# A change to a kernel

A Trainium2 kernel in raw Bass. Each change is traced through the code before it is run; then its result is given, and at the end why.

## The inputs

From the reference program:

~~~python
D_MODEL = 1024
BATCH = 1
SEQ = 512
DEPTH = 2
RET_WIDTH = D_MODEL // 2
RET_HEAD_DIM = 64
RET_HEADS = RET_WIDTH // RET_HEAD_DIM
DIFF_WIDTH = D_MODEL - RET_WIDTH
DIFF_HEAD_DIM = 64
DIFF_V_DIM = 2 * DIFF_HEAD_DIM
DIFF_HEADS = DIFF_WIDTH // DIFF_V_DIM
MIX_WIDTH = RET_WIDTH + DIFF_WIDTH
D_IN_PROJ = 4 * RET_WIDTH + 3 * DIFF_WIDTH
D_FF = -(-8 * D_MODEL // (3 * 256)) * 256
CHUNK = 128
Q_BLOCK = 128
EPS = 1e-6
CTX_LEN = 256
GRID_W = 64
N_MIXERS = 3
HEAD_DIM = 64
N_HEADS = D_MODEL // HEAD_DIM
N_KV_HEADS = max(1, N_HEADS // 4)
NA_WIN_H = 8
NA_WIN_W = 16
NA_QCOLS = 16
NA_KCOLS = NA_QCOLS + NA_WIN_W
SWA_RADIUS = 128
ROPE_THETA = 10000.0
D_FF_2 = ((8 * D_MODEL // 3 + 127) // 128) * 128
CONV_W = 3
RMS_EPS = 1e-6
NEG_INF = -1e30
N_LAYERS_NA = (DEPTH + N_MIXERS - 1) // N_MIXERS
N_LAYERS_SWA = (DEPTH + N_MIXERS - 2) // N_MIXERS
N_LAYERS_GA = (DEPTH + N_MIXERS - 3) // N_MIXERS
_drawn_inputs = setup_inputs
def setup_inputs(seed=0):
    out = dict(first_inputs(seed))
    for name, value in second_inputs(seed + 1).items():
        if name != "x":
            out[name + "_2"] = value
    return out
def setup_inputs(seed=0):
    import zlib
    import numpy as np
    out = dict(_drawn_inputs(seed))
    spreads = {}
    factors = {'ret_norm_g': 4.442,
     'dq_norm_g': 4.166,
     'dk_norm_g': 4.032,
     'lambda_q1': 2.861,
     'diff_norm_g': 3.921,
     'ffn_norm_g': 2.939,
     'ctx_2': 3.268,
     'b_mod_2': 3.475,
     'g_attn_2': 8.0,
     'g_ffn_2': 8.0,
     'na_g_q_2': 8.0,
     'na_g_k_2': 8.0,
     'na_rpb_2': 8.0,
     'swa_g_q_2': 8.0,
     'swa_g_k_2': 21.518,
     'swa_sink_2': 8.0,
     'ffn_conv_b_2': 8.0}
    for name, (base, spread) in spreads.items():
        noise = np.random.default_rng([zlib.crc32(name.encode()), seed]).standard_normal(out[name].shape)
        drawn = base * np.exp(spread * noise) if base else spread * noise
        out[name] = jnp.asarray(drawn.astype(out[name].dtype))
    for name, factor in factors.items():
        out[name] = (out[name] * factor).astype(out[name].dtype)
    return out
~~~

## The kernel

This version passes the check below. Parts that the changes do not touch are left out, as marked.

~~~python
from contextlib import ExitStack
import concourse.bass as bass
from concourse import mybir
import numpy as np
P = 128
D = 1024
KT = D // P
S = 512
C = 256
T2 = S + C
DEPTH = 2
HD = 64
D_FF = 2816
FT = D_FF // P
FH = FT // 2
# ... lines 16 to 21 left out
CTX_AT = S + 2
# ... lines 23 to 29 left out
def _small(name, width):
    SMALL[name] = (sum(w for _, w in SMALL.values()), width)
# ... lines 32 to 34 left out
    ("sink", 16), ("conv", DEPTH * 2 * FT * 4), ("g2_attn", DEPTH * KT * 2), ("g2_ffn", DEPTH * KT * 2),
    ("b_mod", DEPTH * 48 * 2),
):
    _small(_name, _width)
NSMALL = sum(w for _, w in SMALL.values())
IDENT, MEAN64, MEAN128, MEAN1024, ROT = range(5)
# ... lines 41 to 47 stand in the diff
def lo_part(ph, k):
    tiles = POOL_TILES[ph["kind"]]
    if k in tiles:
        return True, ph["h_pool0"] + tiles.index(k) + 1
    return False, ph["h_dve0"] + [t for t in range(KT) if t not in tiles].index(k) + 1
def schedule():
    phases, count = [], {"unit": 0, "norm": 0, "hn": 0, "glu": 0, "conv": 0, "h": 0, "h_pool": 0, "h_dve": 0}
    def add(kind, **kw):
        kw.update(kind=kind, **{k + "0": v for k, v in count.items()})
# ... lines 57 to 65 left out
    def proj(weight, first, units, T, tile0, func="copy"):
# ... lines 67 to 117 left out
    for ph, after in zip(phases, phases[1:]):
# ... lines 119 to 123 left out
    for n, ph in enumerate(phases):
# ... lines 125 to 133 left out
def segments(T, at=S):
    segs = [(0, 0, S, 0)]
    if T == T2:
        segs.append((S, at, C, 1))
    return segs
def _f_y(n):
    return 2 * (n + 1) if n < 4 else 8 + (n - 3)
def build(nc, d, out):
    phases = schedule()
    total_units = phases[-1]["unit0"]
    with ExitStack() as stack:
        def sem(name):
            return stack.enter_context(nc.semaphore(name))
# ... lines 147 to 156 left out
        def sb(name, shape, dt=F32):
            t = at(top[0], shape, dt, name)
            top[0] += nbytes(shape)
            return t
# ... lines 161 to 175 left out
        w_raw = [sb(f"w_raw{i}", [P, UNIT]) for i in range(2)]
        w_hi = [sb(f"w_hi{i}", [P, UNIT], F32R) for i in range(2)]
        w_lo = [sb(f"w_lo{i}", [P, UNIT], F32R) for i in range(2)]
        small = sb("small", [P, NSMALL])
        mats = sb("mats", [P, 5, P])
        mod = sb("mod", [P, DEPTH, 6, KT, 2])
        gs = sb("gs", [P, DEPTH, 2, KT, 2])
        mod_sum = sb("mod_sum", [P, 2])
        zero1 = sb("zero1", [P, 1])
        eps1 = sb("eps1", [P, 1])
# ... lines 186 to 191 stand in the diff
        top[0] += wide_size
        temp_at = top[0]
        temp_size = 4 * nbytes([P, 4 + ACTW])
        top[0] += temp_size
        assert top[0] <= nc.sbuf_usable_end, (top[0], nc.sbuf_usable_end)
        wide = Area(wide_at, wide_size)
        proj = wide("proj", [P, 24, T2])
        proj1 = at(wide_at, [P, 28, S], F32, "proj1")
        wide = Area(wide_at, wide_size)
        a_hi = wide("a_hi", [P, FH, ACTW], F32R)
        a_lo = wide("a_lo", [P, FH, ACTW], F32R)
        wide = Area(wide_at, wide_size)
# ... lines 204 to 210 stand in the diff
        wide = Area(wide_at + nbytes([P, 28, S]), wide_size - nbytes([P, 28, S]))
        mod_w = wide("mod_w", [P, D])
        mod_junk = wide("mod_junk", [P, D])
        silu_c = wide("silu_c", [P, 2, D])
        temp = Area(temp_at, temp_size)
        u_pad = [temp(f"u_pad{i}", [P, 4 + ACTW]) for i in range(2)]
        conv_y = [temp(f"conv_y{i}", [P, ACTW]) for i in range(2)]
        temp = Area(temp_at, temp_size)
        n_sq = [temp(f"n_sq{i}", [P, T2]) for i in range(2)]
# ... lines 220 to 226 stand in the diff
        f_r = [temp(f"f_r{i}", [P, S]) for i in range(2)]
        temp = Area(temp_at, temp_size)
        r_dpos, r_dneg = temp("r_dpos", [P, STRIP]), temp("r_dneg", [P, STRIP])
        temp = Area(temp_at, temp_size)
        glu_g = temp("glu_g", [P, S])
        glu_a = temp("glu_a", [P, S])
# ... lines 233 to 257 left out
        s_band = area("s_band", [P, 9 * P])
        s_nsink = area("s_nsink", [P, 16])
        wide = Area(wide_at + nbytes([P, 12, T2]), wide_size - nbytes([P, 12, T2]))
        s_cos, s_sin = wide("s_cos", [P, S]), wide("s_sin", [P, S])
        s_t1, s_t2 = ([wide(f"s_t{n}{i}", [P, S]) for i in range(2)] for n in (1, 2))
# ... lines 263 to 268 stand in the diff
        ready = sem("ready")
        w_loaded = [sem(f"w_loaded{i}") for i in range(2)]
        w_hi_ready = sem("w_hi_ready")
        w_lo_ready = sem("w_lo_ready")
        mm_done = sem("mm_done")
        acc_free = sem("acc_free")
        mod_loaded, mod_step, mod_kept = sem("mod_loaded"), sem("mod_step"), sem("mod_kept")
# ... lines 276 to 288 stand in the diff
        f_sq_ready, f_sum, f_std, f_recip = sem("f_sq_ready"), sem("f_sum"), sem("f_std"), sem("f_recip")
        f_y_ready = sem("f_y_ready")
        tab = {k: sem("tab_" + k) for k in ("retention", "diff", "na", "swa", "rope")}
        sems = {}
        for k, stage in (("r", "retention"), ("d", "diff"), ("n", "neighbour")):
            sems[k] = {n: sem(f"{stage}_{n}") for n in (
                "staged_act", "staged_dve", "v_turned", "v_kept", "scored", "biased", "negmax",
                "exped", "recip", "probs", "turned", "kept", "summed", "evacuated", "bias", "mask_arg")}
        s_scored, s_biased, s_exped, s_recip = sem("s_scored"), sem("s_biased"), sem("s_exped"), sem("s_recip")
        s_probs, s_turned, s_kept, s_values = sem("s_probs"), sem("s_turned"), sem("s_kept"), sem("s_values")
        s_taken, s_v_turned, s_v_kept, s_sunk = sem("s_taken"), sem("s_v_turned"), sem("s_v_kept"), sem("s_sunk")
        rope_mm, rope_a, rope_b, rope_out = sem("rope_mm"), sem("rope_a"), sem("rope_b"), sem("rope_out")
        rpb_loaded, ctx_in = sem("rpb_loaded"), sem("ctx_in")
        stored = sem("stored")
        block = stack.enter_context(nc.Block())
        def begin(eng, names, others=()):
# ... lines 305 to 316 left out
        def pairs(eng, ph, body, peel=False):
            begin_, end = ph.get("pairs", (0, ph["units"] // 2))
            if begin_ == 0 and (ph["unit0"] == 0 or peel):
                body(0, ph["unit0"] == 0)
                begin_ = 1
            if end - begin_ == 1:
                body(begin_, False)
            elif end > begin_:
                with eng.Fori(begin_, end) as i:
                    body(i, False)
# ... lines 327 to 332 left out
        def mat(i):
            return mats[:, i, :]
        N_INPUTS = 16 * 2
        @block.sync
        def _(sp):
            sp.wait_ge(x_in[2], 16)
            def weights(ph):
                u0 = ph["unit0"]
                def body(i, first):
# ... lines 342 to 354 left out
            for ph in ahead(phases):
                if ph["kind"] == "proj" and ph["func"] == "silu":
                    sp.wait_ge(hn_out, ph["hn0"])
                    sp.dma_start(r_dpos[:], d["dist"][0]).then_inc(tab["retention"], 16)
                    sp.dma_start(r_dneg[:], d["dist"][1]).then_inc(tab["retention"], 16)
                if ph.get("weight") == "swa_qkv" and ph["first"] == 8:
                    sp.wait_ge(n_xn_ready, KT * ph["norm0"])
# ... lines 362 to 387 left out
        def _(pool):
            def split(ph):
                u0, cols = ph["unit0"], ph["K"] * P
                def body(i, first):
# ... lines 392 to 396 left out
            def na_bias(ph):
                q = sems["n"]
                pool.wait_ge(tab["na"], 16)
                def tables(j, first):
                    pool.wait_ge(rpb_loaded, j * 16 + 16)
                    for hd in range(2):
                        if not first:
                            pool.wait_ge(q["biased"], BEGUN + j * 12 + (6 * hd + 4 - 12))
                        for kind, off in enumerate((16, 8, 0)):
                            strip = n_rpb[:, hd, :].rearrange("p (r u) -> p r u", u=48)
                            pool.tensor_tensor(
# ... lines 408 to 410 left out
                                ALU.add).then_inc(q["bias"], 1)
# ... lines 412 to 414 left out
            def rope(ph):
                pool.wait_ge(tab["rope"], 32)
                for n in range(ROPE_TILES):
                    pool.wait_ge(hn_out, ph["hn0"] - ROPE_TILES + n + 1)
                    if n >= 2:
                        pool.wait_ge(rope_out, n - 1)
                    pool.tensor_tensor(s_t2[n % 2][:], proj[:, n, 0:S], s_cos[:], ALU.mult).then_inc(rope_b, 1)
            def lo_tiles(ph, source, T):
                for k in POOL_TILES[ph["kind"]]:
                    pool.wait_ge(h_hi_ready, 8 * ph["h0"] + k + 1)
# ... lines 425 to 432 left out
                    lo_tiles(ph, lambda k: n_xn[k % 4][:, 0:ph["T"]], ph["T"])
# ... lines 434 to 436 left out
                    lo_tiles(ph, lambda k: proj[:, k, 0:ph["T"]], ph["T"])
# ... lines 438 to 440 left out
        def _(pe):
            def tile_ready(ph, k):
                if ph["K"] == FH:
                    pe.wait_ge(a_lo_ready, BEGUN + ph["glu0"] + ph["conv0"] - FH + k + 1)
                elif ph["fresh"]:
                    wait_lo(pe, ph["fresh"], k)
            def unit(ph, i, par, first, beside=None):
                u0, K = ph["unit0"], ph["K"]
                hidden = ph["K"] == FH
                hi, lo = (h_hi, h_lo) if not hidden else (b_hi, b_lo) if u0 < MOD_UNITS else (a_hi, a_lo)
                segs = segments(ph["T"], CTX_AT if hidden else S)
                pe.wait_ge(w_lo_ready, i * 2 + (u0 + par + 1))
                if not first:
                    pe.wait_ge(acc_free, i * 2 + (u0 + par - 1))
                for k in range(K):
                    if isinstance(i, int) and i + par == 0:
                        tile_ready(ph, k)
                    for w, r, begin, end in ((w_hi, hi, k == 0, False), (w_hi, lo, False, False),
                                             (w_lo, hi, False, k == K - 1)):
                        for to, frm, n, _ in segs:
                            last = pe.matmul(acc[par][:, to:to + n], w[par][:, k * P:k * P + P],
                                             r[:, k, frm:frm + n], start=begin, stop=end)
                    if k == K - 1:
                        last.then_inc(mm_done, 1)
                    if beside is not None:
                        beside(K * par + k)
            def rotate(ph, n):
                pe.wait_ge(hn_out, ph["hn0"] - ROPE_TILES + n + 1)
# ... lines 469 to 521 stand in the diff
                pe.wait_ge(acc_free, ph["unit0"])
                with pe.Fori(0, 4) as j:
                    pe.wait_ge(q["staged_act"], j * 1 + (5 * l + 1))
                    pe.wait_ge(q["staged_dve"], j * 2 + (10 * l + 2))
                    def turn_v():
                        for t in range(4):
                            last = pe.transpose(bank(0)[:, t * P:t * P + P], r_v[:, t * P:t * P + P], mat(IDENT))
# ... lines 529 to 627 left out
            def na(ph):
                q = sems["n"]
                with pe.Fori(0, 8) as j:
# ... lines 631 to 667 left out
                    def values(t):
# ... lines 669 to 672 left out
                        if b < 4:
                            o = bank(2 + 4 * hd)[:, b * P:b * P + P]
                            tiles = [KEY_COL[b] // 8, KEY_COL[b] // 8 + 2, 7, 8]
                        else:
                            o = bank(3 + 4 * hd)[:, (b - 4) * P:(b - 3) * P]
                            tiles = [7, 8]
# ... lines 679 to 692 left out
            def swa(ph):
# ... lines 694 to 720 left out
                def turn(s):
# ... lines 722 to 726 left out
                    for hd in range(2):
                        for c in range(5 if 0 < s % 4 < 3 else 4):
                            at_ = (5 * hd + c) * P
                            last = pe.transpose(ps[:, at_:at_ + P], s_s[s % 3][:, hd, c * P:c * P + P], mat(IDENT))
                    last.then_inc(s_turned, 1)
                def values(s):
# ... lines 733 to 736 left out
                    tiles = list(range(max(b - 1, 0), min(b + 2, 4))) + [4, 5]
# ... lines 738 to 754 left out
            for ph in phases:
# ... lines 756 to 764 left out
                elif kind == "retention":
                    pe.wait_ge(hn_out, ph["hn0"])
# ... lines 767 to 771 left out
                elif kind == "na":
                    pe.wait_ge(hn_out, ph["hn0"])
# ... lines 774 to 777 left out
        def _(act):
            begin(act, ("kept",))
            for q in range(4):
                act.dma_start(xT[:, 2 * q:2 * q + 2, 0:S], d["x"][:, 2 * q:2 * q + 2, :]).then_inc(x_in[q], 16)
                if q == 0:
                    act.dma_start(mats[:], d["mats"]).then_inc(constants_in, 16)
# ... lines 784 to 786 left out
            def row(ap):
                return ap.rearrange("p (a n) -> p a n", a=1)
            def hi_part(par, loads, K):
                act.wait_ge(w_loaded[par], loads)
                act.activation(w_hi[par][:, 0:K * P], w_raw[par][:, 0:K * P], ACT.Copy).then_inc(w_hi_ready, 1)
# ... lines 792 to 798 left out
            def units_of(ph, body, peel=0):
# ... lines 800 to 802 left out
                def pair(i, K):
                    def split(par):
                        if K is not None:
                            hi_part(par, i * 16 + (8 * u0 + 32), K)
                    body(i, split)
# ... lines 808 to 815 left out
            def resid(ph):
                T, n0 = ph["norm_T"], ph["norm0"]
                if T == T2:
                    act.wait_ge(ctx_in, 16)
                def body(i, split):
                    for par in range(2):
                        act.wait_ge(mm_done, i * 2 + (ph["unit0"] + par + 1))
                        split(par)
                        if T is not None:
                            act.wait_ge(acc_free, i * 2 + (ph["unit0"] + par + 1))
                            if not (isinstance(i, int) and i == 0):
                                act.wait_ge(n_added, i * 2 + (KT * (n0 - 1) + par))
# ... lines 828 to 830 left out
            def norm(ph):
                n0, T = ph["norm0"], ph["T"]
                if n0 == 0:
                    for k in range(KT):
                        act.wait_ge(x_in[k // 2], 16)
                        if k >= 2:
                            act.wait_ge(n_sum, k - 1)
                        act.activation(n_sq[k % 2][:, 0:T], xT[:, k, 0:T], ACT.Square).then_inc(n_sq_ready, 1)
                    for par in range(2):
                        hi_part(par, 16, KT)
                else:
                    act.activation(stats[:, 20:21], eps1[:], ACT.Sqrt).then_inc(table_in, 1)
# ... lines 843 to 849 stand in the diff
                        act.activation(h_hi[:, k, 0:T], n_xn[k % 4][:, 0:T], ACT.Copy).then_inc(h_hi_ready, 1)
                        continue
                    for to, _, w, c in segments(T):
                        shift = mod[:, ph["layer"], 0 if ph["which"] == "attn" else 3, k, c:c + 1]
                        last = act.activation(h_hi[:, k, to:to + w], n_xn[k % 4][:, to:to + w], ACT.Identity,
                                              bias=shift)
                    last.then_inc(h_hi_ready, 1)
            def take_out(ph):
                def body(i, split):
                    for par in range(2):
                        act.wait_ge(mm_done, i * 2 + (ph["unit0"] + par + 1))
                        dst = proj1 if ph["T"] == S and ph["weight"] == "w_in" else proj
                        if ph["weight"] == "na_qkv":
                            act.activation(by_columns(proj[:, bass.ds(i * 2 + (ph["tile0"] + par), 1), 0:S]),
                                           from_rows(acc[par][:, 0:S]), ACT.Copy)
                            act.activation(proj[:, bass.ds(i * 2 + (ph["tile0"] + par), 1), S:T2],
                                           row(acc[par][:, S:T2]), ACT.Copy).then_inc(acc_free, 1)
                            split(par)
                            continue
                        act.activation(dst[:, bass.ds(i * 2 + (ph["tile0"] + par), 1), 0:ph["T"]],
                                       row(acc[par][:, 0:ph["T"]]),
                                       ACT.Silu if ph["func"] == "silu" else ACT.Copy).then_inc(acc_free, 1)
                        split(par)
                units_of(ph, body)
            def head_norm(ph):
                T, h0 = ph["T"], ph["hn0"]
                dst = proj1 if ph["weight"] == "w_in" else proj
                def square(i, par):
                    act.wait_ge(acc_free, i * 2 + (ph["unit0"] + par + 1))
                    act.activation(row(hn_sq[par][:, 0:T]), dst[:, bass.ds(i * 2 + (ph["tile0"] + par), 1), 0:T],
# ... lines 880 to 890 stand in the diff
                        split(par)
                        square(i, par)
                        if par:
                            root(i, 0)
                        elif not (isinstance(i, int) and i == 0):
                            root(i - 1, 1)
                units_of(ph, body, peel=1 if h0 else 2)
                root(ph["units"] // 2 - 1, 1)
            def glu(ph):
                act.wait_ge(acc_free, ph["unit0"])
                def body(f, split):
# ... lines 902 to 907 left out
                    act.activation(b_hi[:, dyn(f), :], row(glu_a[:]), ACT.Copy).then_inc(glu_hi, 1)
                units_of(ph, body)
            def conv(ph):
                n0, T = ph["conv0"], ph["T"]
                W = ACTW if T == T2 else S
                act.wait_ge(acc_free, ph["unit0"])
                def body(f, split):
                    for par in range(2):
                        act.wait_ge(mm_done, f * 2 + (ph["unit0"] + par + 1))
                        split(par)
                        act.wait_ge(conv_step, BEGUN + f * 7 + 7 * n0)
# ... lines 919 to 921 left out
                    act.wait_ge(conv_step, BEGUN + f * 7 + (7 * n0 + 6))
                    act.activation(conv_y[1][:, 0:W], conv_y[1][:, 0:W], ACT.Silu).then_inc(conv_gate, 1)
                    act.wait_ge(conv_step, BEGUN + f * 7 + (7 * n0 + 7))
                    act.activation(a_hi[:, dyn(f), 0:W], row(conv_y[0][:, 0:W]), ACT.Copy).then_inc(conv_hi, 1)
                units_of(ph, body)
            def retention(ph):
                q, l = sems["r"], ph["layer"]
                def stage(j, scored):
                    act.wait_ge(q["scored"], scored)
                    act.activation(row(r_q[:]), proj1[:, bass.ds(j + 8, 1), :], ACT.Copy).then_inc(q["staged_act"], 1)
                def mask(j, hd):
                    act.wait_ge(q["mask_arg"], BEGUN + j * 4 + (20 * l + 2 * hd + 2))
                    act.activation(r_mask[hd][:], r_mask[hd][:], ACT.Exp).then_inc(q["bias"], 1)
# ... lines 935 to 937 left out
                with act.Fori(0, 4) as j:
                    act.wait_ge(q["v_turned"], BEGUN + j + (4 * l + 1))
                    act.wait_ge(q["summed"], BEGUN + j * 8 + 32 * l)
                    act.activation(r_vs[:].rearrange("p t n -> p (t n)"), bank(0), ACT.Copy).then_inc(q["v_kept"], 1)
# ... lines 942 to 944 left out
            def diff(ph):
# ... lines 946 to 961 left out
                def stage(j, scored):
                    act.wait_ge(q["scored"], scored)
                    act.activation(row(d_q[:]), proj1[:, dyn(j), :], ACT.Copy).then_inc(q["staged_act"], 1)
# ... lines 965 to 998 left out
            def fin1(ph):
# ... lines 1000 to 1002 left out
                def square(n):
# ... lines 1004 to 1028 left out
            def na(ph):
# ... lines 1030 to 1034 left out
                with act.Fori(0, 8) as j:
# ... lines 1036 to 1043 left out
                    def exp(t):
                        w = S if t % 6 < 4 else C
                        act.wait_ge(q["negmax"], j * 12 + (t + 1))
                        act.activation(n_s[t % 3][:, 0:w], n_s[t % 3][:, 0:w], ACT.Exp,
                                       bias=stats[:, 3 + t % 3:4 + t % 3],
# ... lines 1049 to 1064 left out
            def swa(ph):
# ... lines 1066 to 1073 left out
                def exp(s):
                    w, at_ = width(s) + 1, 6 * (s % 3)
                    for hd in range(2):
                        act.wait_ge(s_biased, 2 * s + hd + 1)
                        act.activation(s_s[s % 3][:, hd, 0:w], s_s[s % 3][:, hd, 0:w], ACT.Exp,
                                       bias=stats[:, at_ + hd:at_ + hd + 1], scale=-1.0,
# ... lines 1080 to 1100 left out
            for ph in phases:
# ... lines 1102 to 1124 left out
                elif kind == "na":
                    act.wait_ge(hn_out, ph["hn0"])
# ... lines 1127 to 1134 left out
        def _(dve):
            def row(ap):
                return ap.rearrange("p (a n) -> p a n", a=1)
            begin(dve, ("biased", "evacuated", "mask_arg", "probs"), (conv_step, a_lo_ready))
            dve.memset(zero1[:], 0.0).then_inc(ready, 1)
            dve.memset(eps1[:], EPS).then_inc(ready, 1)
            dve.memset(lgam[:, DEPTH * 16:], 0.0).then_inc(ready, 1)
            dve.wait_ge(ready, 3)
            def setup():
                dve.wait_ge(loaded, N_INPUTS)
                for l in range(DEPTH):
                    for m in range(2):
# ... lines 1147 to 1149 left out
                        dve.tensor_tensor_reduce(lam_prod[:], lam_vec[:, 4 * l + 2 * m, :], lam_vec[:, 4 * l + 2 * m + 1, :],
                                                 1.0, 0.0, ALU.mult, ALU.add, lam[:, n:n + 1]).then_inc(lam_step, 1)
# ... lines 1152 to 1161 left out
                dve.tensor_scalar(col("g_na", 0, 8), col("g_na", 0, 8), HD ** -0.5, None, ALU.mult).then_inc(lam_step, 1)
                dve.tensor_scalar(col("g_swa", 0, 8), col("g_swa", 0, 8), HD ** -0.5, None, ALU.mult).then_inc(lam_step, 1)
                dve.tensor_scalar(lgam[:], lgam[:], -1.0, None, ALU.mult).then_inc(lam_step, 1)
# ... lines 1165 to 1184 left out
            def modulation_end():
# ... lines 1186 to 1190 left out
                for l in range(DEPTH):
                    for w, name in enumerate(("g2_attn", "g2_ffn")):
                        dve.scalar_tensor_tensor(
                            out=gs[:, l, w].rearrange("p k c -> p (k c)"),
                            in0=mod[:, l, 1 + 3 * w].rearrange("p k c -> p (k c)"), scalar=1.0,
                            in1=col(name, 16 * l, 16), op0=ALU.add, op1=ALU.mult).then_inc(mod_ready, 1)
                dve.wait_ge(mod_ready, 5)
            def norm(ph):
                n0, T, g = ph["norm0"], ph["T"], ph["h0"]
                w_i = 0 if ph["which"] == "attn" else 1
# ... lines 1201 to 1208 stand in the diff
                    if k >= 4:
                        wait_lo(dve, ph, k - 4)
                    for to, _, w, c in segments(T):
                        gain = col("g_" + ph["which"], KT * ph["layer"] + k) if ph["block"] == 1 else \
# ... lines 1213 to 1219 stand in the diff
                        for to, _, w, c in segments(T):
                            last = dve.tensor_scalar(n_xn[k % 4][:, to:to + w], n_xn[k % 4][:, to:to + w],
                                                     shift(k, c), None, ALU.add)
                    last.then_inc(n_xn_ready, 1)
                def lo(k):
                    dve.wait_ge(h_hi_ready, KT * g + k + 1)
                    for to, _, w, c in segments(T):
                        last = dve.scalar_tensor_tensor(
                            out=h_lo[:, k, to:to + w], in0=n_xn[k % 4][:, to:to + w],
# ... lines 1229 to 1240 left out
            def head_norm(ph):
                T, h0 = ph["T"], ph["hn0"]
# ... lines 1243 to 1245 left out
                def take(i, par):
                    dve.wait_ge(mm_done, i * 2 + (ph["unit0"] + par + 1))
                    if ph["weight"] == "na_qkv":
                        dve.tensor_copy(by_columns(dst[:, bass.ds(i * 2 + (ph["tile0"] + par), 1), 0:S]),
                                        from_rows(acc[par][:, 0:S]))
                        dve.tensor_copy(dst[:, bass.ds(i * 2 + (ph["tile0"] + par), 1), S:T2],
# ... lines 1252 to 1280 stand in the diff
                    dve.wait_ge(ctx_in, 16)
                if T is not None:
                    dve.wait_ge(a_lo_ready, BEGUN + ph["glu0"] + ph["conv0"])
                    dve.memset(n_sum_sq[:, 0:T], 0.0).then_inc(n_added, 1)
                def body(i, first):
                    if ph["unit0"] < MOD_UNITS:
                        modulation(i, ph["unit0"])
                    for par in range(2):
# ... lines 1289 to 1300 left out
                        if T is not None and not (isinstance(i, int) and i + par == 0):
                            before = KT * (n0 - 1) + par
                            dve.wait_ge(n_sq_ready, i * 2 + (KT * n0 + par))
                            dve.wait_ge(n_added, i * 2 + before)
                            dve.tensor_tensor(n_sum_sq[:, 0:T], n_sum_sq[:, 0:T], n_sq[1 - par][:, 0:T], ALU.add
                                              ).then_inc(n_added, 1)
                pairs(dve, ph, body, T is not None)
            def glu(ph):
                n0 = ph["glu0"]
                with dve.Fori(0, FH) as f:
# ... lines 1311 to 1313 left out
                    dve.wait_ge(a_lo_ready, BEGUN + f + n0)
                    dve.tensor_tensor(glu_a[:], acc[1][:, 0:S], glu_g[:], ALU.mult).then_inc(acc_free, 1)
                    dve.wait_ge(glu_hi, f + (n0 + 1))
                    dve.tensor_tensor(b_lo[:, bass.ds(f, 1), :], row(glu_a[:]),
                                      b_hi[:, bass.ds(f, 1), :].bitcast(F32), ALU.subtract).then_inc(a_lo_ready, 1)
            def conv(ph):
                n0, T, l = ph["conv0"], ph["T"], ph["layer"]
# ... lines 1321 to 1324 left out
                with dve.Fori(0, FH) as f:
# ... lines 1326 to 1328 left out
                    for par in range(2):
                        for j in range(3):
                            y, u = conv_y[par][:, 0:W], u_pad[par][:, 1 + j:1 + j + W]
                            if j == 0:
                                dve.wait_ge(a_lo_ready, BEGUN + f + (ph["glu0"] + n0))
                                dve.wait_ge(acc_free, f * 2 + (ph["unit0"] + par + 1))
                                dve.wait_ge(conv_zero, 6 * (n0 // FH + 1))
                                dve.tensor_scalar(y, u, tap(par, 0), tap(par, 3), ALU.mult, ALU.add
                                                  ).then_inc(conv_step, 1)
                            else:
                                dve.wait_ge(conv_step, BEGUN + f * 7 + (m + 3 * par + j))
                                dve.scalar_tensor_tensor(out=y, in0=u, scalar=tap(par, j), in1=y,
                                                         op0=ALU.mult, op1=ALU.add).then_inc(conv_step, 1)
                    dve.wait_ge(conv_gate, f + (n0 + 1))
# ... lines 1343 to 1345 left out
                    dve.wait_ge(conv_hi, f + (n0 + 1))
# ... lines 1347 to 1396 left out
            def diff(ph):
# ... lines 1398 to 1401 left out
                def bias(j, b):
# ... lines 1403 to 1498 left out
                    dve.tensor_tensor(h_lo[:, n, 0:ph["T"]], proj[:, n, 0:ph["T"]],
                                      h_hi[:, n, 0:ph["T"]].bitcast(F32), ALU.subtract).then_inc(h_dve, 1)
            def na(ph):
# ... lines 1502 to 1507 left out
                def pair(j, first):
                    dve.wait_ge(q["scored"], BEGUN + j * 12)
                    dve.tensor_copy(row(n_k[:]), proj[:, bass.ds(j + 8, 1), :]).then_inc(q["staged_dve"], 1)
                    dve.wait_ge(q["v_turned"], BEGUN + j)
                    dve.tensor_copy(row(n_v[:]), proj[:, bass.ds(j + 16, 1), :]).then_inc(q["staged_dve"], 1)
                    def bias(t):
                        hd, b = divmod(t, 6)
                        w = S if b < 4 else C
                        table = n_bias[:, hd, MASK_KIND[b], :] if b < 4 else n_bias[:, 0, 0, 2 * P:4 * P]
                        dve.wait_ge(q["bias"], j * 6 + (3 * hd + 3))
                        dve.wait_ge(q["scored"], BEGUN + j * 12 + (t + 1))
                        if t >= 3:
                            dve.wait_ge(q["turned"], BEGUN + j * 12 + (t - 2))
                        else:
                            dve.wait_ge(q["turned"], BEGUN + j * 12)
                        dve.memset(pace[:, 2:3], 0.0)
                        dve.tensor_tensor_reduce(n_s[t % 3][:, 0:w], bank(4 + t % 2, w), table, 1.0, NEG,
                                                 ALU.add, ALU.max, stats[:, t % 3:t % 3 + 1]).then_inc(q["biased"], 1)
                        dve.wait_ge(q["biased"], BEGUN + j * 12 + (t + 1))
                        dve.tensor_scalar(stats[:, 3 + t % 3:4 + t % 3], stats[:, t % 3:t % 3 + 1], -1.0, None,
                                          ALU.mult).then_inc(q["negmax"], 1)
                    def probs(t):
                        w = S if t % 6 < 4 else C
                        dve.wait_ge(q["exped"], j * 12 + (t + 1))
                        dve.reciprocal(stats[:, 9 + t % 3:10 + t % 3], stats[:, 6 + t % 3:7 + t % 3]
                                       ).then_inc(q["recip"], 1)
                        dve.wait_ge(q["recip"], j * 12 + (t + 1))
                        dve.tensor_scalar(n_s[t % 3][:, 0:w], n_s[t % 3][:, 0:w], stats[:, 9 + t % 3:10 + t % 3],
                                          None, ALU.mult).then_inc(q["probs"], 1)
                    for t in range(13):
                        if t == 2 and not first:
                            evacuate(j - 1, 1)
                        if t == 9:
                            evacuate(j, 0)
                        if t < 12:
                            bias(t)
                        if t >= 1:
                            probs(t - 1)
# ... lines 1546 to 1569 left out
            def swa(ph):
# ... lines 1571 to 1575 left out
                def bias(s):
# ... lines 1577 to 1584 left out
                    for hd in range(2):
                        at_ = 6 * (s % 3) + hd
# ... lines 1587 to 1589 left out
                def probs(s):
                    w, at_ = width(s), 6 * (s % 3)
# ... lines 1592 to 1645 left out
def constants():
# ... lines 1647 to 1650 left out
    mats = np.zeros((P, 5, P), np.float32)
# ... lines 1652 to 1665 left out
        first = np.clip(c - 8, 0, GRID - 16)
# ... lines 1667 to 1670 left out
    before = np.where(k >= p, 0.0, NEG)
    after = np.where(k <= p, 0.0, NEG)
# ... lines 1673 to 1682 left out
def lay_out(i):
    def units(w):
        L, K, N = w.shape
# ... lines 1686 to 1740 left out
    for n, (_, width) in SMALL.items():
# ... lines 1742 to 1758 left out
~~~

## The check

Each version is built for the chip and then run in the instruction-level simulator with its race detector on. The run must end, and the outputs must be finite and agree with the reference within bounds. A version can fail by a data race, a semaphore race, a deadlock, NaN or inf, wrong values, a read of memory that it has not written, or a refusal by the build. The simulator fills memory that was never written with NaN and refuses most reads of bytes that still belong to an earlier tile.

## Change 1, to the kernel above

~~~diff
--- before.py
+++ after.py
@@ -41,7 +41,7 @@
 MOD_UNITS = 2 * DEPTH * 48
 BEGUN = 1
 ROPE_TILES = 10
-ROPE_AT = {3: 0, 4: 1, 9: 2, 10: 3, 12: 4, 13: 5, 15: 6}
+ROPE_AT = {6: 0, 7: 1, 9: 2, 10: 3, 12: 4, 13: 5, 15: 6}
 KEY_COL = [0, 8, 24, 32]
 MASK_KIND = [0, 1, 1, 2]
 POOL_TILES = {"norm": (2, 4, 6), "fin1": (0, 1, 2, 4, 6), "fin2": (0, 2, 4, 6)}
@@ -186,6 +186,8 @@
         lgam = sb("lgam", [P, DEPTH * 16 + 2])
         lam = sb("lam", [P, 16])
         stats = sb("stats", [P, 24])
+        n_rs = sb("n_rs", [P, T2 // P])
+        hn_rs = [sb(f"hn_rs{i}", [P, T2 // P, 2]) for i in range(2)]
         pace = sb("pace", [P, 4])
         wide_at = top[0]
         wide_size = nbytes([P, 24, T2])
@@ -204,7 +206,6 @@
         b_hi = wide("b_hi", [P, FH, S], F32R)
         b_lo = wide("b_lo", [P, FH, S], F32R)
         wide = Area(wide_at, wide_size)
-        n_rstd = wide("n_rstd", [P, T2])
         n_xn = [wide(f"n_xn{i}", [P, T2]) for i in range(4)]
         lam_vec = wide("lam_vec", [P, DEPTH * 4, HD])
         lam_prod = wide("lam_prod", [P, HD])
@@ -220,7 +221,6 @@
         n_sum_sq = temp("n_sum_sq", [P, T2])
         temp = Area(temp_at, temp_size)
         hn_sq = [temp(f"hn_sq{i}", [P, T2]) for i in range(2)]
-        hn_r = [temp(f"hn_r{i}", [P, T2]) for i in range(2)]
         temp = Area(temp_at, temp_size)
         d_s_more = [temp(f"d_s{i}", [P, S]) for i in (6, 7)]
         f_sq = [temp(f"f_sq{i}", [P, S]) for i in range(2)]
@@ -263,6 +263,8 @@
         ps = stack.enter_context(nc.psum_tensor("ps", [P, 8 * 512], F32))
         acc = [ps[:, 1024 * i:1024 * i + 1024] for i in range(2)]
         sums = [ps[:, 2048 + 1024 * i:3072 + 1024 * i] for i in range(2)]
+        n_token = sums[1][:, 1000:1000 + T2 // P]
+        hn_token = [sums[i][:, 1008:1008 + 2 * T2 // P] for i in range(2)]
         def bank(i, n=512):
             return ps[:, 512 * i:512 * i + n]
         loaded = sem("loaded")
@@ -276,13 +278,13 @@
         silu_c_ready, mod_ready = sem("silu_c_ready"), sem("mod_ready")
         lam_step, lam_exp = sem("lam_step"), sem("lam_exp")
         n_sq_ready, n_sum, n_std = sem("n_sq_ready"), sem("n_sum"), sem("n_std")
-        n_recip, n_xn_ready, n_scaled, n_added = sem("n_recip"), sem("n_xn_ready"), sem("n_scaled"), sem("n_added")
+        n_recip, n_cast, n_xn_ready, n_scaled, n_added = sem("n_recip"), sem("n_cast"), sem("n_xn_ready"), sem("n_scaled"), sem("n_added")
         h_hi_ready = sem("h_hi_ready")
         h_pool, h_dve = sem("h_pool"), sem("h_dve")
         x_in = [sem(f"x_in{i}") for i in range(4)]
         constants_in, table_in = sem("constants_in"), sem("table_in")
         hn_sq_ready, hn_sum, hn_std = sem("hn_sq_ready"), sem("hn_sum"), sem("hn_std")
-        hn_recip, hn_out = sem("hn_recip"), sem("hn_out")
+        hn_recip, hn_cast, hn_out = sem("hn_recip"), sem("hn_cast"), sem("hn_out")
         a_lo_ready = sem("a_lo_ready")
         conv_step, conv_gate, conv_hi = sem("conv_step"), sem("conv_gate"), sem("conv_hi")
         conv_zero, glu_hi = sem("conv_zero"), sem("glu_hi")
@@ -469,53 +471,90 @@
                 if n >= 2:
                     pe.wait_ge(rope_a, n - 1)
                 else:
-                    pe.wait_ge(hn_std, ph["hn0"])
+                    pe.wait_ge(hn_out, ph["hn0"])
                 pe.matmul(bank(6 + n % 2), mat(ROT), proj[:, n, 0:S], start=True, stop=True).then_inc(rope_mm, 1)
             def units_beside_rotations(ph):
+                tail = ends[0]
+                ends[0] = None
                 def beside(at_):
+                    tail(at_)
                     if at_ in ROPE_AT:
                         rotate(ph, ROPE_AT[at_])
                 for par in range(2):
                     unit(ph, 0, par, False, beside)
             def plain_units(ph):
+                tail = ends[0]
+                ends[0] = None
                 def body(i, first):
                     for par in range(2):
-                        unit(ph, i, par, first)
-                pairs(pe, ph, body, ph["fresh"] is not None or ph["K"] == FH)
+                        unit(ph, i, par, first, tail if isinstance(i, int) and i + par == 0 else None)
+                pairs(pe, ph, body, ph["fresh"] is not None or ph["K"] == FH or tail is not None)
             def head_sum(ph, n, par):
                 pe.wait_ge(hn_sq_ready, n + (ph["hn0"] + 1))
-                for to, _, w, _ in segments(ph["T"]):
-                    last = pe.matmul(sums[par][:, to:to + w], mat(MEAN64), hn_sq[par][:, to:to + w],
-                                     start=True, stop=True)
+                for t in range(ph["T"] // P):
+                    last = pe.matmul(hn_token[par][:, 2 * t:2 * t + 2], hn_sq[par][:, t * P:t * P + P],
+                                     mats[:, MEAN64, 0:P:HD], start=True, stop=True)
                 last.then_inc(hn_sum, 1)
+            def head_cast(ph, n, par):
+                pe.wait_ge(hn_recip, n + (ph["hn0"] + 1))
+                if not isinstance(n, int):
+                    pe.wait_ge(hn_out, n + (ph["hn0"] - 1))
+                elif n + ph["hn0"] >= 2:
+                    pe.wait_ge(hn_out, n + ph["hn0"] - 1)
+                for t in range(ph["T"] // P):
+                    for h in range(2):
+                        last = pe.matmul(sums[par][HD * h:HD * h + HD, t * P:t * P + P],
+                                         hn_rs[par][:, t, h:h + 1].broadcast_to([P, HD]), mat(IDENT),
+                                         start=True, stop=True)
+                        if t == ph["T"] // P - 1:
+                            last.then_inc(hn_cast, 1)
+            ends = [None]
             def normed_units(ph):
-                first = ph["unit0"] == 0
-                unit(ph, 0, 0, first)
+                first, n = ph["unit0"] == 0, ph["units"]
+                unit(ph, 0, 0, first, ends[0])
                 unit(ph, 0, 1, first)
                 head_sum(ph, 0, 0)
-                if ph["units"] > 2:
-                    with pe.Fori(1, ph["units"] // 2) as i:
-                        unit(ph, i, 0, False)
-                        head_sum(ph, i * 2 - 1, 1)
-                        unit(ph, i, 1, False)
-                        head_sum(ph, i * 2, 0)
-                head_sum(ph, ph["units"] - 1, 1)
+                def pair(i):
+                    unit(ph, i, 0, False)
+                    head_sum(ph, i * 2 - 1, 1)
+                    head_cast(ph, i * 2 - 2, 0)
+                    unit(ph, i, 1, False)
+                    head_sum(ph, i * 2, 0)
+                    head_cast(ph, i * 2 - 1, 1)
+                if n > 2:
+                    pair(1)
+                    with pe.Fori(2, n // 2) as i:
+                        pair(i)
+                def tail(k):
+                    if k == 2:
+                        head_sum(ph, n - 1, 1)
+                        head_cast(ph, n - 2, 0)
+                    if k == 5:
+                        head_cast(ph, n - 1, 1)
+                ends[0] = tail
             def norm(ph):
-                n0, segs = ph["norm0"], segments(ph["T"])
-                def add_up(square, begin, end):
-                    for to, _, w, _ in segs:
-                        last = pe.matmul(sums[0][:, to:to + w], mat(MEAN1024), square[:, to:to + w],
-                                         start=begin, stop=end)
-                    return last
+                n0, tiles = ph["norm0"], range(ph["T"] // P)
+                def add_up(t, square, begin, end):
+                    to = bank(t, 1) if n0 == 0 else n_token[:, t:t + 1]
+                    return pe.matmul(to, square[:, t * P:t * P + P], mats[:, MEAN1024, 0:1], start=begin, stop=end)
                 if n0 == 0:
                     for k in range(KT):
                         pe.wait_ge(n_sq_ready, k + 1)
-                        add_up(n_sq[k % 2], k == 0, k == KT - 1).then_inc(n_sum, 1)
+                        for t in tiles:
+                            last = add_up(t, n_sq[k % 2], k == 0, k == KT - 1)
+                        last.then_inc(n_sum, 1)
                 else:
                     pe.wait_ge(n_added, KT * n0)
-                    add_up(n_sum_sq, True, False)
                     pe.wait_ge(n_sq_ready, KT * n0 + KT)
-                    add_up(n_sq[1], False, True).then_inc(n_sum, 1)
+                    for t in tiles:
+                        add_up(t, n_sum_sq, True, False)
+                        last = add_up(t, n_sq[1], False, True)
+                    last.then_inc(n_sum, 1)
+                pe.wait_ge(n_recip, n0 + 1)
+                for t in tiles:
+                    last = pe.matmul(sums[0][:, t * P:t * P + P], n_rs[:, t:t + 1].broadcast_to([P, P]), mat(IDENT),
+                                     start=True, stop=True)
+                last.then_inc(n_cast, 1)
             def retention(ph):
                 q = sems["r"]
                 l = ph["layer"]
@@ -843,7 +882,7 @@
                     act.wait_ge(table_in, n0)
                     act.wait_ge(mm_done, ph["unit0"])
                 act.wait_ge(n_sum, 8 + n0)
-                act.activation(n_rstd[:, 0:T], sums[0][:, 0:T], ACT.Sqrt, bias=eps1[:]).then_inc(n_std, 1)
+                act.activation(n_rs[:, 0:T // P], ps[:, 0:4 * S:S] if n0 == 0 else n_token[:, 0:T // P], ACT.Sqrt, bias=eps1[:]).then_inc(n_std, 1)
                 for k in range(KT):
                     act.wait_ge(n_xn_ready, KT * n0 + k + 1)
                     if ph["block"] == 1 or k in POOL_TILES["norm"]:
@@ -880,11 +919,8 @@
                                    ACT.Square).then_inc(hn_sq_ready, 1)
                 def root(i, par):
                     act.wait_ge(hn_sum, i * 2 + (h0 + par + 1))
-                    if isinstance(i, int):
-                        act.wait_ge(hn_out, max(2 * i + h0 + par - 1, h0))
-                    else:
-                        act.wait_ge(hn_out, i * 2 + (h0 + par - 1))
-                    act.activation(hn_r[par][:, 0:T], sums[par][:, 0:T], ACT.Sqrt, bias=eps1[:]).then_inc(hn_std, 1)
+                    act.activation(hn_rs[par][:, 0:T // P, :].rearrange("p t h -> p (t h)"),
+                                   hn_token[par][:, 0:2 * T // P], ACT.Sqrt, bias=eps1[:]).then_inc(hn_std, 1)
                 def body(i, split):
                     for par in range(2):
                         act.wait_ge(mm_done, i * 2 + (ph["unit0"] + par + 1))
@@ -1201,8 +1237,8 @@
                 if n0 == 0:
                     dve.wait_ge(constants_in, 32)
                 dve.wait_ge(n_std, n0 + 1)
-                dve.reciprocal(n_rstd[:, 0:T], n_rstd[:, 0:T]).then_inc(n_recip, 1)
-                dve.wait_ge(n_recip, n0 + 1)
+                dve.reciprocal(n_rs[:, 0:T // P], n_rs[:, 0:T // P]).then_inc(n_recip, 1)
+                dve.wait_ge(n_cast, n0 + 1)
                 def shift(k, c):
                     return mod[:, ph["layer"], 3 * w_i, k, c:c + 1]
                 def normed(k):
@@ -1213,7 +1249,7 @@
                             gs[:, ph["layer"], w_i, k, c:c + 1]
                         last = dve.scalar_tensor_tensor(
                             out=n_xn[k % 4][:, to:to + w], in0=xT[:, k, to:to + w], scalar=gain,
-                            in1=n_rstd[:, to:to + w], op0=ALU.mult, op1=ALU.mult)
+                            in1=sums[0][:, to:to + w], op0=ALU.mult, op1=ALU.mult)
                     if ph["block"] == 2 and k in POOL_TILES["norm"]:
                         last.then_inc(n_scaled, 1)
                         dve.wait_ge(n_scaled, 3 * (n0 - 2 * DEPTH) + k // 2)
@@ -1252,29 +1288,36 @@
                                         row(acc[par][:, S:T2])).then_inc(acc_free, 1)
                     else:
                         dve.tensor_copy(tile(i, par), row(acc[par][:, 0:T])).then_inc(acc_free, 1)
+                def invert(i, par):
+                    dve.wait_ge(hn_std, i * 2 + (h0 + par + 1))
+                    r = hn_rs[par][:, 0:T // P, :].rearrange("p t h -> p (t h)")
+                    dve.reciprocal(r, r).then_inc(hn_recip, 1)
                 def scale(i, par):
-                    dve.wait_ge(hn_std, i * 2 + (h0 + par + 1))
-                    dve.reciprocal(hn_r[par][:, 0:T], hn_r[par][:, 0:T]).then_inc(hn_recip, 1)
-                    dve.wait_ge(hn_recip, i * 2 + (h0 + par + 1))
+                    dve.wait_ge(hn_cast, i * 4 + (2 * h0 + 2 * par + 2))
                     dve.scalar_tensor_tensor(out=tile(i, par), in0=tile(i, par),
                                              scalar=dcol(ph["gains"][0], i * 2 + (ph["gains"][1] + par)),
-                                             in1=row(hn_r[par][:, 0:T]), op0=ALU.mult, op1=ALU.mult
+                                             in1=row(sums[par][:, 0:T]), op0=ALU.mult, op1=ALU.mult
                                              ).then_inc(hn_out, 1)
                 beside = ph["unit0"] < MOD_UNITS
+                last = ph["units"] // 2 - 1
                 if beside:
                     modulation(0, ph["unit0"])
                 take(0, 0)
                 take(0, 1)
-                scale(0, 0)
-                if ph["units"] > 2:
-                    with dve.Fori(1, ph["units"] // 2) as i:
+                invert(0, 0)
+                if last:
+                    with dve.Fori(1, last + 1) as i:
                         if beside:
                             modulation(i, ph["unit0"])
                         take(i, 0)
+                        invert(i - 1, 1)
+                        scale(i - 1, 0)
+                        take(i, 1)
+                        invert(i, 0)
                         scale(i - 1, 1)
-                        take(i, 1)
-                        scale(i, 0)
-                scale(ph["units"] // 2 - 1, 1)
+                invert(last, 1)
+                scale(last, 0)
+                scale(last, 1)
             def resid(ph):
                 T, n0 = ph["norm_T"], ph["norm0"]
                 if T == T2:
~~~

### Trace

1. The hunks, in order.
- `ROPE_AT`: rotations 0 and 1 move from slots 3, 4 to 6, 7.
- New SBUF: `n_rs` [P,6] and two `hn_rs` [P,6,2].
- `n_rstd` leaves the wide area, so `n_xn`, `lam_vec` and `lam_prod` move down 768 floats. `hn_r` leaves temp.
- `n_token` is `sums[1]` columns 1000..1005. `hn_token[par]` is `sums[par]` columns 1008..1019.
- New semaphores `n_cast` and `hn_cast`.
- PE: token-major sums, casts through an identity, and a tail deferred into the next phase. The norm is likewise.
- ACT: `Sqrt` on the small tiles; `root` loses its `hn_out` wait.
- DVE: `n_cast` wait, PSUM `in1`, `invert` split from `scale`.

2. Are the sums right? `square[:, t*P:t*P+P]` is stationary and `mats[:, MEAN1024, 0:1]` moving, so out is [128 tokens, 1]. The head form moves columns 0 and 64, giving [tokens, 2 heads]. The cast has stationary `n_rs[:, t:t+1].broadcast_to([P, P])` and an identity: out[m, n] = n_rs[n, t]. The head cast writes 64 partitions from 0 or 64, both valid column starts. The algebra holds.

3. Do `start` flags wipe an open group? The Trainium skill says a starting matmul clears written bits over the whole 2 KiB bank. For n0 == 0 four groups stay open across k, but `bank(t, 1)` gives each its own bank 0..3, and ACT reads `ps[:, 0:4 * S:S]`, columns 0, 512, 1024, 1536. For n0 > 0 each t opens and closes its pair before the next t. Head sums are single matmuls. No partial sum is lost.

4. Do the relocated SBUF buffers collide? `n_xn` takes floats 0..3071 of wide and `lam_vec`/`lam_prod` 3072..3647, which is `proj1` tiles 6 and 7; before they lay in tiles 7 and 8 (3840..4415). Tile 7 was thus already shared. The call site of `setup` is left out. `n_xn[0]` over old `n_rstd` bytes is written after `n_cast`, hence after ACT's `mm_done` wait and `n_std`.

5. Norm chain: ACT `n_std`, DVE reciprocal `n_recip` n0+1, PE cast `n_cast`, DVE `normed`. `in1=sums[0]` is the only PSUM input beside SBUF `xT`, which is legal. Later PE writes to `sums[0]` come after a fresh first unit whose `tile_ready` covers all eight tiles, so the reads are done.

6. Head loop counts. Each cast increments `hn_cast` for h = 0 and 1 at the last t, two per tile. `scale` waits `4i + 2*h0 + 2*par + 2`: tile 0 needs 2, tile 1 needs 4, tile 4 needs 10. These match.

7. Deadlock? Trip i: PE unit(i,0), sum 2i-1, cast 2i-2, unit(i,1), sum 2i, cast 2i-1. Cast 2i-2 needs `invert(i-1,0)`, made in the preceding DVE trip. DVE's `invert(i-1,1)` needs `root(i-1,1)`, which ACT issues after `square(i,0)`, after `take(i,0)`. No cycle. Cast with n=0, hn0=0 skips the wait; Fori n=2 asks for hn0+1, made by `scale(0,0)`.

8. The tail: at k==2 sum n-1 and cast n-2, at k==5 cast n-1, inside the next phase's first unit. That unit's `acc_free` needs only takes. Rotation 0 at slot 6 waits for all `hn_out`, after both casts are issued. With n=2 (one pair) `last` is 0 and DVE runs invert(0,0), invert(0,1), two scales. SP's silu wait on `hn_out` would matter if that phase followed directly; the schedule lines are left out.

9. `hn_rs` overwritten early, now that `root` lost its wait? `root(i,0)` waits for sum 2i; cast 2i-2 stands before that sum on PE, and matmuls complete in program order. The same holds for par 1. Closed by `act.wait_ge(hn_sum, i * 2 + (h0 + par + 1))`.

10. PSUM banks in the head loop. `sums[0]` is banks 4 and 5; `hn_token[0]` at 1008 lies in bank 5, columns 496..507. With T = 512 the cast and `scale` use bank 4 only, so nothing meets. In the `na_qkv` head norm, DVE's `take` copies `S:T2`, so T is 768: `scale` reads `sums[0][:, 0:768]`, bank 4 and columns 0..255 of bank 5. `hn_token[1]` and `sums[1]` share bank 7 the same way.

11. Is `scale(i-1,0)` ordered before PE's `head_sum(2i,0)`, which writes bank 5? That sum waits only `hn_sq_ready` ≥ 2i+hn0+1. The increment is from `square(i,0)`, which needs `acc_free` from `take(i,0)`. DVE order is `take(i,0)`, `invert(i-1,1)`, `scale(i-1,0)`: the take precedes the scale, so it proves nothing about it.

12. Earlier PE waits: cast 2i-2 waits `hn_out` ≥ 2i-3+hn0, covering scale 2i-4. Unit(i,1) waits `acc_free` ≥ 2i+u0, takes through (i-1,1). The one adequate `hn_out` wait is in `head_cast(2i, 0)`, after the sum. For i=2: sum 4 writes bank 5 while scale 2 may still be reading bank 5; known `hn_out` is hn0+1, and hn0+3 is required.

13. Par 1: sum 2i-1 writes bank 7, and its square follows `take(i-1,1)`, while `scale(i-2,1)` comes after that take and `invert(i-1,0)`. No wait covers it either. ACT's `root` reading the tokens has the same gap against that scale.

14. Does it matter when bytes differ? Columns 496..507 and 0..255 are disjoint. The Trainium skill says two engines in one bank and quadrant at once collide even on disjoint columns, and asks for guards by bank. In usual timing a whole 48-matmul unit lies between cast and sum, so actual overlap is unlikely; the defect is the missing order.

15. Weighing: algebra, counts and deadlock close on the printed lines. What remains is the unordered bank 5 and bank 7 sharing in the T = 768 head norms, met in the neighbourhood projection. A detector working by bank would report it; one working by bytes alone would not. The forecast is a data race as a PSUM bank conflict, with real doubt.

Verdict before the run: it fails with a data race (chance of passing: 47 in 100).

### Result

The version failed with a data race.

~~~text
PsumBankConflict: PSUM bank conflict (core 0): PE WRITE(ps) and the earlier DVE READ(ps) both use PSUM bank 5, partitions 0-31, and nothing orders them: the earlier instruction is DVE instruction #1417 and engine PE is only synchronized with DVE instructions through #1415.
Prior Instruction I-13855 : DVE TensorScalarPtr out=[dt.float32@proj24_72_set:R[DVE_tmp_13853][[18432, 128], [1, 768]]] in=[dt.float32@proj24_72_set:R[DVE_tmp_13853][[18432, 128], [1, 768]], dt.float32@small10_58_set:R[DVE_tmp_13860][[738, 128], [1, 1]], dt.float32@ps_set+2048:[[4096, 128], [1, 768]]] op0=AluOpType.mult reverse0=False op1=AluOpType.mult reverse1=False apply_transpose=False is_tensor_scalar_addr=False is_scalar_tensor_tensor=True is_tensor_tensor_scan=False negate_second_output=False  update:S[hn_out]++1
Current Instruction I-5048 :  PE Matmult wait:S[hn_sq_ready]>=19 out=[dt.float32@ps_set+3056:[[4096, 128], [1, 2]]] in=[dt.float32@mats11_59_set+128:[[640, 128], [64, 2]], dt.float32@hn_sq046_94_set:[[768, 128], [1, 128]]] start_tensor_calc=True stop_tensor_calc=True tile_size=(128, 128) tile_position=(0, 0) 
~~~

## Trying a fix

Steps 11 and 12 found it: the current PE Matmult waiting `hn_sq_ready` >= 19 is a `head_sum` writing bank 5; the prior DVE instruction #1417 is a `scale` reading 768 columns, and PE knows DVE only through #1415. The `hn_out` wait in `head_cast` stands one call late.

~~~diff
--- before.py
+++ after.py
@@ -492,4 +492,8 @@
             def head_sum(ph, n, par):
                 pe.wait_ge(hn_sq_ready, n + (ph["hn0"] + 1))
+                if not isinstance(n, int):
+                    pe.wait_ge(hn_out, n + (ph["hn0"] - 1))
+                elif n + ph["hn0"] >= 2:
+                    pe.wait_ge(hn_out, n + ph["hn0"] - 1)
                 for t in range(ph["T"] // P):
                     last = pe.matmul(hn_token[par][:, 2 * t:2 * t + 2], hn_sq[par][:, t * P:t * P + P],
@@ -498,8 +502,4 @@
             def head_cast(ph, n, par):
                 pe.wait_ge(hn_recip, n + (ph["hn0"] + 1))
-                if not isinstance(n, int):
-                    pe.wait_ge(hn_out, n + (ph["hn0"] - 1))
-                elif n + ph["hn0"] >= 2:
-                    pe.wait_ge(hn_out, n + ph["hn0"] - 1)
                 for t in range(ph["T"] // P):
                     for h in range(2):
~~~

Sum n now follows scale n-2, which covers banks 5 and 7, the later `root` reads and cast n, since each cast follows its own sum. Sum 2i needs scale 2i-2, whose cast PE has already issued; sum 2i-1 needs scale 2i-3, fed in the previous trip, so no cycle appears. The tail keeps the same order across phases. A second fault in the later rotations or norms, whose lines are partly left out, remains the main risk. Chance of passing: 77 in 100.

The patched version passed the check.

The run confirms that ordering sum n after scale n-2 removes the conflict, without a deadlock or a later fault; it was not run on a chip. The patch cures the fault for both banks. The wait taken out of `head_cast` is implied, because each cast follows its own sum on PE. The try's "one call late" understates the gap: in the loop, cast 2i-1, unit(i+1,0) and sum 2i+1 stand between sum 2i and the wait in cast 2i. The token layout, the casts and the deferred tail all stay. What is given up is the overlap of a `head_sum` with the earlier `scale` of its parity. With T = 768 that overlap was the fault. With T = 512 the `scale` reads only bank 4 or 6, so the patch adds an order there that this `scale` and sum do not need.

## Why change 1 failed

The deciding rule is in the Trainium skill's PSUM page: two engines in one bank and quadrant need ordering even on disjoint columns. Before change 1, `scale` read `hn_r` in SBUF, so no DVE read of `sums` stood behind the takes that `hn_sq_ready` reports, and `root`, on ACT, was the reader of those banks. A chip raises an error on real overlap; here a whole matmul unit separates cast 2i-2 from sum 2i, so overlap is unlikely.

The trace in hindsight. The forecast was right, by the real cause. Steps 10 to 12 decided it; their counts hold.

Step 13 is false in "ACT's `root` reading the tokens has the same gap against that scale": in the loop `root(i-1,1)` follows `square(i,0)`, whose `acc_free` wait needs `take(i,0)`, which DVE issues after `scale(i-2,1)`. Only the phase's final root lacks this. Its bank 7 write race stands on the printed lines; the message does not show it. The patched version closes both, since the wait in `head_sum` serves either parity and the final root follows its sum.

Step 15's doubt is settled: the checker works by bank and partitions. Steps 4 and 8 left parts to unprinted lines.

To carry over. When a change makes a vector operation read its operand from PSUM instead of SBUF, list every bank its full width covers. Check that every read or write by another engine in the same quadrants of those banks, at any column, is ordered before or after that read. A wait that is met by an earlier instruction on the reading engine does not put an access after the read.
